# A change to a kernel

A Trainium2 kernel in Tile. Each change is traced through the code before it is run; then its result is given, and at the end why.

## The inputs

From the reference program:

~~~python
D_MODEL = 1024
BATCH = 1
SEQ = 512
DEPTH = 2
GRID_W = 64
CTX_LEN = 256
N_MIXERS = 2
N_CONV_LAYERS = (DEPTH + 1) // 2
N_ATTN_LAYERS = DEPTH // 2
CONV_WIDTH = 31
HEAD_DIM = 64
N_HEADS = D_MODEL // HEAD_DIM
N_KV_HEADS = N_HEADS // 4
GQA_GROUP = N_HEADS // N_KV_HEADS
QKV_DIM = (N_HEADS + 2 * N_KV_HEADS) * HEAD_DIM
WINDOW = 128
BLOCK = 128
ROPE_BASE = 10000.0
D_FF = 2816
FFN_CONV_WIDTH = 3
EPS = 1e-6
NEG = -1e30
DEPTH_2 = 1
MIX_WIDTH = D_MODEL
ATTN_HEADS = 6
ATTN_KV_HEADS = 2
ATTN_GROUP = ATTN_HEADS // ATTN_KV_HEADS
ATTN_WIDTH = ATTN_HEADS * HEAD_DIM
ATTN_KV_WIDTH = ATTN_KV_HEADS * HEAD_DIM
BLOCK_Q = 128
N_BUCKETS = 32
MAX_EXACT = N_BUCKETS // 2
MAX_DISTANCE = WINDOW
RWKV_HEADS = 6
RWKV_HEAD_DIM = 64
RWKV_WIDTH = RWKV_HEADS * RWKV_HEAD_DIM
D_DECAY_LORA = 32
D_AAA_LORA = 32
D_MV_LORA = 16
D_GATE_LORA = 64
RWKV_SHIFT_COLS = 3 * RWKV_WIDTH + D_DECAY_LORA + D_AAA_LORA + D_GATE_LORA
MEM_TOKENS = 256
MEM_HEADS = 4
CONV_WIDTH_2 = 3
def setup_inputs(seed=0):
    out = dict(first_inputs(seed))
    for name, value in second_inputs(seed + 1).items():
        if name != "x":
            out[name + "_2"] = value
    return out
def setup_inputs(seed=0):
    import zlib
    import numpy as np
    out = dict(_drawn_inputs(seed))
    spreads = {}
    factors = {'norm1_g': 3.09,
     'conv_b_pw1': 8.0,
     'conv_b_dw': 4.605,
     'conv_ln_g': 2.749,
     'conv_ln_b': 7.936,
     'conv_b_pw2': 4.519,
     'attn_sink': 64.0,
     'ffn_b_dw': 4.151,
     'attn_q_norm_2': 5.678,
     'attn_k_norm_2': 5.225,
     'attn_sinks_2': 41.488,
     'rwkv_w2_2': 8.394,
     'rwkv_k_k_2': 26.946,
     'rwkv_ln_b_2': 33.91,
     'mem_norm_g_2': 6.989,
     'mem_q_norm_2': 8.0,
     'mem_k_norm_2': 8.0,
     'conv_b_2': 11.91,
     'rel_bias_2': 4.381,
     'rwkv_a2_2': 3.026,
     'rwkv_k_a_2': 4.545,
     'rwkv_ln_w_2': 6.387,
     'ffn_norm_g_2': 2.743}
    for name, (base, spread) in spreads.items():
        noise = np.random.default_rng([zlib.crc32(name.encode()), seed]).standard_normal(out[name].shape)
        drawn = base * np.exp(spread * noise) if base else spread * noise
        out[name] = jnp.asarray(drawn.astype(out[name].dtype))
    for name, factor in factors.items():
        out[name] = (out[name] * factor).astype(out[name].dtype)
    return out
~~~

## The kernel

This version passes the check below. Parts that the changes do not touch are left out, as marked.

~~~python
import math
from contextlib import ExitStack, contextmanager
import numpy as np
import concourse.bass as bass
import concourse.tile as tile
from concourse import mybir
F32 = mybir.dt.float32
F32R = mybir.dt.float32r
AF = mybir.ActivationFunctionType
ALU = mybir.AluOpType
AX = mybir.AxisListType
PSUM = bass.MemoryType.PSUM
D = 1024
KT = D // 128
SEQ = 512
# ... lines 16 to 40 left out
def build(tc, ins, out, stop=None, dbg=None):
# ... lines 42 to 44 left out
def _build(ctx, tc, ins, out, stop, dbg):
    nc = tc.nc
    pe, act, dve, pool, sp = nc.tensor, nc.scalar, nc.vector, nc.gpsimd, nc.sync
# ... lines 48 to 72 left out
    def ps(cols=512, tag="mm", parts=128):
        n = cur.turn.get(tag, 0)
        cur.turn[tag] = n + 1
        p, bufs = cur.tags[tag][n % len(cur.tags[tag])]
        return p.tile([parts, cols], F32, tag=tag, bufs=bufs, name=tag)
    def wk(cols, tag, bufs=1, dt=F32, parts=128, first=False):
        p, bufs = cur.sm, cur.bufs.get(tag, bufs)
        if cur.st and tag in ("cv", "u"):
            n = cur.turn.get(tag, 0)
            cur.turn[tag] = n + 1
            p, bufs = (cur.st, 2) if first or n % bufs < 2 else (p, bufs - 2)
        return p.tile([parts, cols], dt, tag=tag, bufs=bufs, name=tag)
# ... lines 85 to 87 left out
    sp.dma_start(out=vec, in_=ins["vecs"])
    ident = cst.tile([128, 128], F32, name="ident")
    sp.dma_start(out=ident, in_=ins["ident"])
# ... lines 91 to 99 left out
    def load_unit(src, u, cols=2048):
        raw = cur.wp.tile([128, 2048], F32, tag="raw", bufs=cur.raw, name="raw")
        sp.dma_start(out=raw[:, :cols], in_=src[u][:, :cols])
        return raw
    def split_w(raw, h, p=None):
# ... lines 105 to 109 left out
        hi = p.tile([128, 1024], F32R, tag="wh", bufs=n, name="wh")
        lo = p.tile([128, 1024], F32R, tag="wl", bufs=n, name="wl")
# ... lines 112 to 114 left out
    def first_up(wup):
        cur.nw, cur.early_w = 0, True
        raw = cur.wa.tile([128, 1024], F32, tag="raw", bufs=1, name="raw")
        sp.dma_start(out=raw, in_=wup[0][:, 0:1024])
        return split_w(raw, 0, cur.wa)
    def mm3(pieces, w, xs, first, last, mcol):
        whi, wlo = w
        xhi, xlo = xs
        c = slice(mcol, mcol + 128)
        for p, s in pieces:
            pe.matmul(p, whi[:, c], xhi[:, s], start=first, stop=False)
        for p, s in pieces:
            pe.matmul(p, whi[:, c], xlo[:, s], start=False, stop=False)
        for p, s in pieces:
            pe.matmul(p, wlo[:, c], xhi[:, s], start=False, stop=last)
# ... lines 130 to 132 left out
    def stats_R(tiles, T, pre=None):
        nt = T // 128
        S = None
        for k, row in enumerate(tiles):
            with early(k):
# ... lines 138 to 142 left out
                if S is None:
                    S = q
                else:
                    S2 = wk(T + 6, "u", 3, first=True)
                    dve.tensor_tensor(out=S2[:, :T], in0=S[:, :T], in1=q[:, :T], op=ALU.add)
                    S = S2
        pc = ps(nt, tag="aux")
# ... lines 150 to 152 left out
    def rstd_from(pc, nt, scale=1.0 / D, eps=eps_t):
# ... lines 154 to 160 left out
            pb = ps(n * 128, tag="aux")
# ... lines 162 to 164 left out
    def rms_R(tiles, T, R=None):
        pc, nt = stats_R(tiles, T)
# ... lines 167 to 173 left out
    def ffn(first, h, X, R, wup, wdn, fw, fb, T, shifted, g2, finish=None, CH=2, hook=None):
# ... lines 175 to 222 left out
        def up(j):
            cur.early_w = j < FT - 2
            if j:
                raw = load_unit(wup, j)
                ca = conv_in(j, split_w(raw, 0))
            else:
                ca = conv_in(j, first)
                raw = cur.wp.tile([128, 2048], F32, tag="raw", bufs=cur.raw, name="raw")
# ... lines 231 to 238 left out
        def down(fs):
# ... lines 240 to 245 left out
            for m in range(KT):
# ... lines 247 to 251 left out
                for i, (p, _) in enumerate(pieces):
                    hs = h[m][i]
# ... lines 254 to 288 left out
    def new_X(T=TOK + 2):
# ... lines 290 to 295 left out
        sp.dma_start(out=t, in_=ins["ada1"][cb, kp])
        return t
    def ada_pe(u, scp):
        g, k = divmod(u, KT)
        if k == 0:
            cur.ada = ps(512, tag="aux")
# ... lines 302 to 307 left out
        row = wk(512, "arow", 1)
        act.copy(out=row, in_=p)
        pc = ps(512, tag="aux")
# ... lines 311 to 316 left out
    def ada_dve(i, units):
        for cb in range(12):
            both = cb < 4
# ... lines 320 to 331 left out
            pc = ps(8, tag="aux")
# ... lines 333 to 342 left out
    def shift_cols(X, i, chunk, n=2):
# ... lines 344 to 352 left out
    NPE = (4, 4, 4, 4, 4, 4, 4, 5)
    ORD = (8, 'x', 9, 10, 'q', 11)
    LAT, CT = slice(0, SEQ), slice(SEQ, TOK)
    cur.raw, cur.w = 3, 3
# ... lines 357 to 360 left out
    with sub("a_x", "xp"), sub("a_w", "wp"), sub("a_s", "sm"):
# ... lines 362 to 372 left out
        S = None
        for k in range(KT):
# ... lines 375 to 377 left out
            if S is None:
                S = q
            else:
                S2 = wk(AW, "accp", 2)[:, 0:TOK]
                dve.tensor_tensor(out=S2, in0=S, in1=q, op=ALU.add)
                S = S2
        pc = ps(6)
# ... lines 385 to 401 left out
        X = new_X(TOK)
# ... lines 403 to 421 left out
        shifts, parts = {}, {}
        dwt = wk(512, "dwt")
        sp.dma_start(out=dwt, in_=ins["dwt"])
# ... lines 425 to 430 left out
        def pw1(j):
# ... lines 432 to 439 left out
            else:
                pC2 = pC
                raw = load_unit(ins["pw1"], j)
# ... lines 443 to 482 left out
        def dwconv(j, dg, which=(0, 1)):
            n, S, acc = NPE[j], shifts[j], parts[j]
# ... lines 485 to 501 left out
                p = ps(a.stop - a.start, tag="aux")
# ... lines 503 to 506 left out
        def sums(j, which=(0, 1), sq=None):
# ... lines 508 to 530 left out
        def norm_stats(i):
# ... lines 532 to 536 left out
            pt = ps(64 * n)
# ... lines 538 to 566 left out
        X = new_X(TOK)
        tiles = [(ps(512), ps(256)) for _ in range(3)]
# ... lines 569 to 583 left out
        for i, s in enumerate((LAT, CT)):
            for k in range(KT):
# ... lines 586 to 588 left out
                if i == 0 or k < 4:
                    for w, t in zip(ws2, tiles):
                        mm3([(t[i], s)], w, X[k], k == 0, k == KT - 1, k * 128)
        for w, t in zip(ws2, tiles):
            for k in range(4, KT):
                mm3([(t[1], CT)], w, X[k], False, k == KT - 1, k * 128)
# ... lines 595 to 599 left out
        for m in range(3, KT):
            t = (ps(512), ps(256))
            w, = pw2_weights((m,))
            for k in range(KT):
                mm3([(t[0], LAT), (t[1], CT)], w, X[k], k == 0, k == KT - 1, k * 128)
# ... lines 605 to 609 left out
    with sub("b_x", "xp", "right"), sub("b_a", "wa", "right"), sub("b_t", "st", "right"), sub("b_s", "sm", "right"), sub("b_g", "gt"), sub("b_w", "wp"):
        X = new_X()
        with early(0):
            shift_cols(X, 0, 3)
            gp = gain("gp20", "n2g0", 0, 4)
            first = first_up(ins["up0"])
# ... lines 616 to 621 left out
        def hook(j):
            for _ in range(48 * (j + 1) // (FT - 1) - 48 * j // (FT - 1)):
                next(steps, None)
        ffn(first, h, X, R, ins["up0"], ins["dn0"], "f0_w", "f0_b", TOK, True, [mod[0][:, 40:48, q] for q in range(2)], hook=hook)
        for _ in steps:
# ... lines 627 to 634 left out
    cur.raw, cur.w, cur.early_w = 2, 2, False
# ... lines 636 to 660 left out
    sp.dma_start(out=rope, in_=ins["rope"])
    mask = wk(640 + 512, "mask")
    sp.dma_start(out=mask, in_=ins["mask1"])
# ... lines 664 to 666 left out
    def proj(w, u):
# ... lines 668 to 675 left out
        act.copy(out=s2, in_=pa[:, 0:2])
        for n, (p, _, s) in enumerate(pieces):
            o = slice(256 * n, 256 * n + 256)
            dve.tensor_tensor(out=u[:, o], in0=p[:, 2:258] if n == 0 else p, in1=R[:, o], op=ALU.mult)
        for n, s in enumerate((slice(0, 512), slice(512, 768))):
            act.activation(out=u[:, s], in_=u[:, s], func=AF.Identity, bias=s2[:, n : n + 1])
    def rotate(u, sw):
        for b in range(4):
            sp.dma_start(out=sw[32 * b : 32 * b + 32], in_=u[32 * (b ^ 1) : 32 * (b ^ 1) + 32, :512])
# ... lines 685 to 689 left out
    def key_value(m):
        if m % 2 == 0:
            cur.raw2 = load_unit(ins["qkv"], m // 2)
        u = crk(TOK + 6, "u")[:, :TOK]
        proj(split_w(cur.raw2, m % 2), u)
        if m < 10:
            rotate(u, crk(TOK + 2, "cv")[:, :512])
            for i in range(2):
                g, r, o = 2 * (m - 8) + i, slice(64 * i, 64 * i + 64), slice(64 - 64 * i, 128 - 64 * i)
                act.activation(out=kh[g][r], in_=u[r], func=AF.Copy)
                dve.tensor_tensor(out=kl[g][r], in0=u[r], in1=kh[g][r], op=ALU.subtract)
                sp.dma_start(out=kh[g][o].bitcast(F32), in_=kh[g][r].bitcast(F32))
                sp.dma_start(out=kl[g][o].bitcast(F32), in_=kl[g][r].bitcast(F32))
        else:
            g = slice(2 * (m - 10), 2 * (m - 10) + 2)
            for t0, n in ((0, 4), (4, 2)):
                pt = ps(n * 128, tag="aux")
                for t in range(n):
                    pe.transpose(pt[:, t * 128 : (t + 1) * 128], u[:, (t0 + t) * 128 : (t0 + t + 1) * 128], ident)
                act.copy(out=va[:, t0 : t0 + n, g], in_=pt.rearrange("p (t g d) -> p t g d", t=n, g=2))
    def normed():
        for k in range(KT):
# ... lines 712 to 715 left out
            dve.scalar_tensor_tensor(out=XQ[k][1], in0=t, scalar=s, in1=XQ[k][0].bitcast(F32), op0=ALU.add, op1=ALU.subtract)
# ... lines 717 to 720 left out
    SBUF, PBUF = 8, 4
# ... lines 722 to 726 left out
    def queries(g):
        raw = load_unit(ins["qkv"], g)
        for j in range(2):
            u = cq.tile([128, 512], F32, tag="qu", bufs=2, name="qu")
            p = ps(512)
            gemm_up([(p, slice(0, 512))], split_w(raw, j), XQ)
            act.mul(out=u, in_=p, mul=-0.125)
            rotate(u, cq.tile([128, 512], F32, tag="sw", bufs=1, name="sw"))
            lo = cq.tile([128, 512], F32R, tag="ql", bufs=2, name="ql")
            q = [qp[g % 2].tile([128, 512], F32R, tag="qs", bufs=4, name="qs") for i in range(2)]
            for i in range(2):
                r = slice(64 * i, 64 * i + 64)
                act.activation(out=q[i][r], in_=u[r], func=AF.Copy)
            for i in range(2):
                r = slice(64 * i, 64 * i + 64)
                dve.tensor_tensor(out=lo[r], in0=u[r], in1=q[i][r], op=ALU.subtract)
                sp.dma_start(out=q[i][64 - 64 * i : 128 - 64 * i].bitcast(F32), in_=lo[r].bitcast(F32))
# ... lines 744 to 753 left out
    with sub("c_b", "oa"), sub("c_a", "sm", "right"), banks("c_p1", mm=1), banks("c_p2", sc=2), banks("c_p0", po=1), banks("c_p3", aux=2):
        qp[1] = cur.sm
        def attend(g, b):
# ... lines 757 to 763 left out
            for i in range(4):
# ... lines 765 to 772 left out
                P.append(s)
# ... lines 774 to 778 left out
            for i in range(4):
                pool.tensor_tensor(out=P[i][:, :W], in0=P[i][:, :W], in1=l4[:, i : i + 1].to_broadcast([128, W]), op=ALU.mult)
            po = ps(256, tag="po")
            keys = blocks + [4, 5]
            for n, t in enumerate(keys):
                pt = ps(512, tag="aux")
                for i in range(4):
                    pe.transpose(pt[:, i * 128 : (i + 1) * 128], P[i // 2 + i % 2 * 2][:, n * 128 : (n + 1) * 128], ident)
                p = wk(512, "p", 3)
                act.copy(out=p, in_=pt)
# ... lines 789 to 794 left out
            act.activation(out=oh, in_=o, func=AF.Copy)
            dve.tensor_tensor(out=ol, in0=o, in1=oh, op=ALU.subtract)
        def wo(g, cols=512, tags=("mm",)):
            raw = load_unit(ins["wo"], g)
            ws = [split_w(raw, 0), split_w(raw, 1)]
            for c0 in range(0, 512, cols):
                for m in range(KT):
                    t = tags[m % len(tags)]
                    p = (ps(512) if t == "mm" else ps(1024, tag="sc"))[:, 0:cols]
                    for i in range(2):
                        mm3([(p, slice(c0, c0 + cols))], ws[i], [x[:, i] for x in ob[g]], i == 0, i == 1, m * 128)
                    dve.scalar_tensor_tensor(out=hl[m][:, c0 : c0 + cols], in0=p, scalar=mod[1][:, 16 + m, 0:1], in1=hl[m][:, c0 : c0 + cols], op0=ALU.mult, op1=ALU.add)
                    cur.done[m] = tc.cur_priority
        for g in range(4):
            for b in range(4):
# ... lines 810 to 812 left out
                if (g, b) in WOP:
                    with tc.issue_after(cur.mark.ins) if WOI else ExitStack():
# ... lines 815 to 824 left out
    sp.dma_start(out=blk2, in_=ins["blk2"])
    def head_sums(pc, tiles, T):
        nt = T // 128
        for i, t in enumerate(tiles):
            q = wk(T + 2, "cv", 3)
            act.activation(out=q[:, :T], in_=t, func=AF.Square)
            for b in range(nt):
                c = (i * nt + b) * 2
                pe.matmul(pc[:, c : c + 2], q[:, b * 128 : (b + 1) * 128], blk2, start=True, stop=True)
    def head_bcast(r, i, T):
        nt = T // 128
        x = wk(T + 6, "u", 3)
        dve.tensor_copy(out=x[:, :T].rearrange("p (c d) -> p c d", d=64), in_=r[:, 2 * nt * i : 2 * nt * (i + 1)].unsqueeze(2).to_broadcast([128, 2 * nt, 64]))
        pb = ps(T, tag="aux")
        for b in range(nt):
            pe.transpose(pb[:, b * 128 : (b + 1) * 128], x[:, b * 128 : (b + 1) * 128], ident)
        return pb
    def head_norm(tiles, T, gains):
        n = 2 * len(tiles) * (T // 128)
        pc = ps(n, tag="aux")
        head_sums(pc, tiles, T)
        r = wk(48, "hr", 2)
        act.activation(out=r[:, :n], in_=pc, func=AF.Sqrt, scale=1.0 / 64, bias=eps_t)
        dve.reciprocal(out=r[:, :n], in_=r[:, :n])
        for i, t in enumerate(tiles):
            pb = head_bcast(r, i, T)
            dve.scalar_tensor_tensor(out=t, in0=pb, scalar=gains[i], in1=t, op0=ALU.mult, op1=ALU.mult)
    def stack_q(src, e, dst):
        r, o = slice(64 * e, 64 * e + 64), slice(64 - 64 * e, 128 - 64 * e)
        act.activation(out=dst[r], in_=src[r], func=AF.Copy)
        dve.tensor_tensor(out=dst[o], in0=src[r], in1=dst[r], op=ALU.subtract)
    def double_k(src, e, hi, lo):
        r = slice(64 * e, 64 * e + 64)
        for o in (slice(0, 64), slice(64, 128)):
            act.activation(out=hi[o], in_=src[r], func=AF.Copy)
        for o in (slice(0, 64), slice(64, 128)):
            dve.tensor_tensor(out=lo[o], in0=src[r], in1=hi[r], op=ALU.subtract)
    def token_v(src, nt, dst):
        pt = ps(nt * 128, tag="aux")
        for t in range(nt):
            pe.transpose(pt[:, t * 128 : (t + 1) * 128], src[:, t * 128 : (t + 1) * 128], ident)
        act.copy(out=dst, in_=pt.rearrange("p (t g d) -> p t g d", t=nt, g=2))
    hl1 = [[t] for t in hl]
    mkp = ctx.enter_context(ExitStack())
    mkv = mkp.enter_context(tc.tile_pool(name="mkv", bufs=1, side="right", reuse_waits="tile"))
# ... lines 870 to 873 left out
    cur.raw, cur.w = 3, 4
    with (sub("d_a", "wa"), sub("d_x", "xp"), sub("d_s", "sm"), sub("d_m", "mem"), sub("d_g", "gt"), sub("d_w", "wp"),
          banks("d_p2", aux=2), banks("d_p1", mm=3), banks("d_p0", mm=3)):
        X = new_X(SEQ + 2)
        with early(0):
            shift_cols(X, 1, 3, 1)
            gp = gain("gp21", "n2g1", 1, 4, 1)
            first = first_up(ins["up1"])
# ... lines 882 to 885 left out
        def memory():
            old, cur.sm = cur.sm, cur.mem
            mt = [wk(256, f"mt{k}") for k in range(KT)]
            for k in range(KT):
                sp.dma_start(out=mt[k], in_=ins["memT"][k])
# ... lines 891 to 893 left out
            pc, nt = stats_R([[t] for t in mt], 256)
            r = rstd_from(pc, nt)
            RM = wk(256, "RM")
            bcast_tokens(r, nt, RM)
            for m in range(4):
                if m % 2 == 0:
                    raw = load_unit(ins["mkv"], m // 2)
                p = ps(256)
                gemm_up([(p, slice(0, 256))], split_w(raw, m % 2), XM)
# ... lines 903 to 911 left out
        ffn(first, hl1, X, R, ins["up1"], ins["dn1"], "f1_w", "f1_b", SEQ, True, [mod[1][:, 40:48, 0]], hook=lambda j: memory() if j == MEMJ else None)
# ... lines 913 to 925 left out
    att.enter_context(banks("e_p2", aux=2))
    att.enter_context(banks("e_p1", sc=2, po=1, tr=1))
    cur.raw, cur.w, cur.early_w = 2, 2, False
    def tm(cols, tag, bufs, dt=F32):
        return mixp.tile([128, cols], dt, tag=tag, bufs=bufs, name=tag)
    def wa(cols, tag, bufs=1, dt=F32, parts=128):
        return cur.am.tile([parts, cols], dt, tag=tag, bufs=bufs, name=tag)
# ... lines 933 to 938 left out
    for i, n in enumerate(("qn", "mqn")):
# ... lines 940 to 942 left out
    sp.dma_start(out=oneh, in_=ins["onehot"])
    rb = wa(6, "rb", parts=33)
    dve.memset(rb[32:33], -1e30)
    sp.dma_start(out=rb[0:32], in_=ins["rel_bias"])
    scr = ctx.enter_context(tc.tile_pool(name="scr", bufs=1, space=bass.MemoryType.DRAM)).tile([128, 6 * 384], F32, name="scr")
    def relative_bias():
        for hh in range(6):
            pb = ps(384, tag=("po", "tr")[hh % 2])
            pe.matmul(pb, rb[:, hh : hh + 1].to_broadcast([33, 128]), oneh, start=True, stop=True)
            wide = tm(512, ("bt", "kt")[hh % 2], 1)[:, 0:384]
            act.copy(out=wide, in_=pb)
            sp.dma_start(out=scr[:, hh * 384 : (hh + 1) * 384], in_=wide)
        skew = bass.AP(tensor=scr.tensor, offset=scr.offset + 127, ap=[[6 * 384 - 1, 128], [384, 6], [1, 256]])
        sp.dma_start(out=bias, in_=skew)
    def soft_tail(P, l4, W):
        dve.reciprocal(out=l4[:, : len(P)], in_=l4[:, : len(P)])
        for i, s in enumerate(P):
            pool.tensor_tensor(out=s, in0=s, in1=l4[:, i : i + 1].to_broadcast([128, W]), op=ALU.mult)
        return P
    def soft_sink(qts, kt, masks, sinks, sink4, W):
# ... lines 963 to 965 left out
        for i in range(n):
# ... lines 967 to 973 left out
            P.append(s)
        dve.tensor_tensor(out=e4[:, :n], in0=sink4, in1=m4[:, :n], op=ALU.subtract)
# ... lines 976 to 978 left out
    def soft_plain(q, hi, lo):
        m4, n4, l4 = wa(4, "m4", 3), wa(4, "n4", 3), wa(4, "l4", 3)
        P = []
        for b0 in (0, 2):
            sc = ps(512, tag="sc")
            for b in range(2):
                qb, o = q[:, (b0 + b) * 128 : (b0 + b + 1) * 128], sc[:, b * 256 : (b + 1) * 256]
                pe.matmul(o, qb, hi, start=True, stop=False)
                pe.matmul(o, qb, lo, start=False, stop=True)
            dve.tensor_reduce(out=m4[:, b0 : b0 + 2], in_=sc.rearrange("p (b j) -> p b j", b=2), axis=AX.X, op=ALU.max)
            dve.tensor_scalar(out=n4[:, b0 : b0 + 2], in0=m4[:, b0 : b0 + 2], scalar1=-1.0, scalar2=None, op0=ALU.mult)
            for b in range(2):
                s = wa(256, "s", SBUF)
                act.activation(out=s, in_=sc[:, b * 256 : (b + 1) * 256], func=AF.Exp, bias=n4[:, b0 + b : b0 + b + 1], accum_out=l4[:, b0 + b : b0 + b + 1])
                P.append(s)
        return soft_tail(P, l4, 256)
    def transposed(P, j):
        n = 128 * len(P)
        pt = ps(n, tag="tr")
        for i, x in enumerate(P):
            pe.transpose(pt[:, i * 128 : (i + 1) * 128], x[:, j * 128 : (j + 1) * 128], ident)
        t = wa(512, "p", PBUF)[:, :n]
        act.copy(out=t, in_=pt)
        return t
    def memory_attention(i):
# ... lines 1004 to 1009 left out
        act.copy(out=oa[3 + i], in_=po)
    def sliding_attention(b):
# ... lines 1012 to 1015 left out
        for g in range(2):
            hs = [3 * g + i for i in range(3)]
            P += soft_sink([qa[x][:, c] for x in hs], (kah[g][:, k0 : k0 + W], kal[g][:, k0 : k0 + W]), [bias[:, x, 256 - W :] for x in hs], [V("sink2", x) for x in hs], V("sink2", 3 * g, 3), W)
# ... lines 1019 to 1021 left out
        for g, parts in ((0, ((0, slice(0, 256)), (1, slice(0, 128)))), (1, ((1, slice(128, 384)), (0, slice(256, 384))))):
            for j in range(nt):
                for e, s in parts:
                    pe.matmul(po[64 * e : 64 * e + 64, s], vaa[:, k0 // 128 + j, g], p[j][e][:, s], start=j == 0, stop=j == nt - 1)
        for i in range(3):
            act.copy(out=oa[i][:, c], in_=po[:, i * 128 : (i + 1) * 128])
    E05 = float(np.exp(np.float32(-0.5)))
# ... lines 1029 to 1032 left out
    def v4(x):
        return x.rearrange("p (t c) -> p t c", t=4)
    def prep(i):
        o = B()
        mm = "mm" if i else "aux"
# ... lines 1038 to 1053 left out
        pool.tensor_tensor(out=sw, in0=L, in1=sw, op=ALU.subtract)
# ... lines 1055 to 1057 left out
        act.copy(out=o.lend, in_=lam[:, 63:512:64])
# ... lines 1059 to 1062 left out
        pc = ps(8, tag="aux")
        for b in range(4):
            pe.matmul(pc[:, 2 * b : 2 * b + 2], q[:, b * 128 : (b + 1) * 128], blk2, start=True, stop=True)
        rn = tm(8, "rn", 2)
        act.activation(out=rn, in_=pc, func=AF.Sqrt)
# ... lines 1068 to 1070 left out
        dve.tensor_copy(out=x.rearrange("p (c d) -> p c d", d=64), in_=rn.unsqueeze(2).to_broadcast([128, 8, 64]))
        pb = ps(512, tag="aux")
        for b in range(4):
            pe.transpose(pb[:, b * 128 : (b + 1) * 128], x[:, b * 128 : (b + 1) * 128], ident)
        kkn = q
        dve.scalar_tensor_tensor(out=kkn, in0=pb, scalar=V("k_k", i), in1=k, op0=ALU.mult, op1=ALU.mult)
        o.AR = AR = tp(1024, "AR").rearrange("p (t s c) -> p t s c", t=4, s=2)
        dve.tensor_tensor(out=AR[:, :, 0], in0=v4(kkn), in1=v4(sw), op=ALU.mult)
        pool.tensor_tensor(out=AR[:, :, 1], in0=v4(r), in1=v4(lam), op=ALU.mult)
# ... lines 1080 to 1091 left out
        o.RH = RH = tp(1024, "RH").rearrange("p (t e c) -> p t e c", t=4, e=2)
        o.BT, o.KT, o.VT = [tp(512, n, "q") for n in ("BT", "KT", "VT")]
        for n, (src, dst) in enumerate(((AR, None), (bt, o.BT), (kt, o.KT), (v, o.VT))):
            pt = ps(512, tag="aux")
            for b in range(4):
                pe.transpose(pt[:, b * 128 : (b + 1) * 128], src[:, b, 0] if dst is None else src[:, b * 128 : (b + 1) * 128], ident)
            if dst is None:
                act.copy(out=RH[:, :, :, 0:64], in_=pt.rearrange("p (t e c) -> p t e c", t=4, e=2))
            else:
                act.copy(out=dst, in_=pt)
        return o
    cur.bufs = {"u": 4, "cv": 4}
    with sub("e_x", "xp"), sub("e_w", "wp"), sub("e_t", "sm"):
        X = new_X(SEQ)
# ... lines 1106 to 1108 left out
        pc, _ = stats_R(hl1, SEQ)
        r1 = rstd_from(pc, 4)
        pc, _ = stats_R(hl1, SEQ, V("fg", 0, 8))
        t = wk(4, "t4", 2)
        dve.tensor_tensor(out=t, in0=pc, in1=r1[:, :4], op=ALU.mult)
# ... lines 1114 to 1120 left out
        def shifted(u, m, dst):
            d = wk(514, "cv", 3)
            pool.tensor_tensor(out=d[:, :512], in0=u[:, 0:512], in1=u[:, 1:513], op=ALU.subtract)
# ... lines 1124 to 1126 left out
        def product(n):
            raw = cur.wp.tile([128, 1024], F32, tag="raw", bufs=cur.raw, name="raw")
            sp.dma_start(out=raw, in_=ins["w_in"][n])
            products[n] = ps(512, tag=ETAG[n] if n < len(ETAG) else "mm")
            gemm_up([(products[n], slice(0, 512))], split_w(raw, 0), X)
        for n in range(len(ETAG)):
            product(n)
        for n, (name, i) in enumerate(order):
# ... lines 1135 to 1140 left out
            if name in ("l", "r", "k", "v"):
                pool.memset(u[:, 0:1], 0.0)
                dve.tensor_tensor(out=u[:, 1:513], in0=p, in1=R, op=ALU.mult)
            else:
                u = u[:, 0:512]
                dve.tensor_tensor(out=u, in0=p, in1=R, op=ALU.mult)
            if name in ("l", "r", "k", "v"):
                shifted(u, {"r": 0, "k": 3, "v": 6, "l": 9}[name] + i, lora if name == "l" else rkv[name][i])
                if n == PREPN:
                    sp.dma_start(out=rc1, in_=ins["rwc"][:, 0:640])
                    lw = tm(384, "lw", 1)
# ... lines 1152 to 1162 stand in the diff
                continue
            if name == "va":
                token_v(u, 4, vaa)
            else:
                head_norm([u], 512, [V("kn") if name == "ka" else gq[:, 0:1] if name == "qa" else gq[:, 1:2]])
                for e in range(2):
                    if name == "ka":
                        double_k(u, e, kah[e], kal[e])
                    else:
                        stack_q(u, e, (qa if name == "qa" else qm)[2 * i + e])
# ... lines 1173 to 1189 left out
    mix.enter_context(sub("f_p", "sm"))
    prp = cur.sm
    st = [first_prep, None, None]
    att.close()
    mix.enter_context(sub("e_r", "sm"))
    mix.enter_context(banks("r_p0", mm=2, aux=2))
    mix.enter_context(banks("r_p1", rw=RW, **({"wo": 1} if RW == 3 else {})))
    obh, obl = [[mixp.tile([128, 512], F32R, tag=f"{n}{i}", name=f"ob{n}{i}") for i in range(3)] for n in "rk"]
    def ftmp():
        return wk(512, "f", 4)
# ... lines 1200 to 1275 stand in the diff
                cr, b = hs[n % 2], n // 2
                pz, px = pzx[n % 2][hr, b * 64 : b * 64 + 64], pzx[n % 2][hr, 256 + b * 64 : 320 + b * 64]
                vc = slice(b * 128 + 64 * e, b * 128 + 64 * e + 64)
                pe.matmul(pz, G[e][cr, b, 0:64], o.BT[cr, vc], start=True, stop=True)
# ... lines 1280 to 1288 stand in the diff
        S = ftmp()
        XS = ftmp()
        for q in range(2):
            dve.tensor_tensor(out=half(XS, q), in0=pzx[q][:, 256:512].rearrange("p (b c) -> p b c", b=4), in1=lend[:, q::2].unsqueeze(2).to_broadcast([128, 4, 64]), op=ALU.mult)
        act.copy(out=S[:, 64:128], in_=XS[:, 0:64])
        for n in range(1, 7):
            p = ps(64, tag="aux")
# ... lines 1296 to 1315 stand in the diff
        q = ftmp()
        act.activation(out=q, in_=y, func=AF.Square)
        pc = ps(8, tag="aux")
        for b in range(4):
            pe.matmul(pc[:, 2 * b : 2 * b + 2], q[:, b * 128 : (b + 1) * 128], blk2, start=True, stop=True)
        rn = wk(8, "rn", 2)
        act.activation(out=rn, in_=pc, func=AF.Sqrt, scale=1.0 / 64, bias=gn_t)
        dve.reciprocal(out=rn, in_=rn)
        x = ftmp()
        dve.tensor_copy(out=x.rearrange("p (c d) -> p c d", d=64), in_=rn.unsqueeze(2).to_broadcast([128, 8, 64]))
        pb = ps(512, tag="aux")
        for b in range(4):
            pe.transpose(pb[:, b * 128 : (b + 1) * 128], x[:, b * 128 : (b + 1) * 128], ident)
# ... lines 1329 to 1333 left out
        act.activation(out=obh[i], in_=y, func=AF.Copy)
        dve.tensor_tensor(out=obl[i], in0=y, in1=obh[i], op=ALU.subtract)
        if stop == "f":
            dump(f"ob{i}", y)
    def w_out_attention():
        xs = []
        for k in range(5):
            xs.append((wk(512, "oh", 5, F32R), tm(512, "of", 5, F32R) if k else wk(512, "ol", 1, F32R)))
            act.activation(out=xs[k][0], in_=oa[k], func=AF.Copy)
            dve.tensor_tensor(out=xs[k][1], in0=oa[k], in1=xs[k][0], op=ALU.subtract)
        for m in range(KT):
            raw, hi, lo = wk(640, "wr"), wk(640, "wh", dt=F32R), wk(640, "wl", dt=F32R)
            sp.dma_start(out=raw, in_=ins["w_oa"][m])
            act.activation(out=hi, in_=raw, func=AF.Copy)
            dve.tensor_tensor(out=lo, in0=raw, in1=hi, op=ALU.subtract)
            p = ps(512, tag="wo")
            for k in range(5):
# ... lines 1351 to 1370 stand in the diff
        w_out_attention()
    grams(0, st[0])
    for l in range(5):
        level(st[0], l)
    st[1] = prep(1)
    grams(1, st[1])
    finish(0, st[0])
    st[2] = prep(2)
    for l in range(5):
        level(st[1], l)
# ... lines 1381 to 1393 left out
    cur.raw, cur.w = 3, 4
    with (sub("g_a", "wa"), sub("g_x", "xp"), sub("g_t", "st"), sub("g_s", "sm"), sub("g_g", "gt"), sub("g_w", "wp"),
          banks("g_p2", aux=2), banks("g_p1", mm=2), banks("g_p0", mm=4)):
        X = new_X(SEQ)
        with early(0):
            first = first_up(ins["up2"])
# ... lines 1400 to 1403 left out
        ffn(first, hl1, X, R, ins["up2"], ins["dn2"], "f2_w", "f2_b", SEQ, False, None, finish=lambda m: sp.dma_start(out=out[m], in_=hl[m]))
def _cols(v):
    return np.asarray(v).reshape(-1, 128).T
# ... lines 1407 to 1411 left out
def _rope():
    t = np.arange(SEQ)
    inv = np.float32(10000.0) ** (-np.arange(16, dtype=np.float32) / np.float32(16))
    ang = np.concatenate([(t // 64).astype(np.float32)[:, None] * inv, (t % 64).astype(np.float32)[:, None] * inv], axis=1).T
    c, s = np.cos(ang), np.sin(ang)
    return np.concatenate([np.concatenate([c] * 4), np.concatenate([-s, s] * 2)], axis=1).astype(np.float32)
def _mask1():
    q, k = np.arange(128)[:, None], np.arange(128)[None, :]
    prev = np.where(q - (k - 128) <= 128, 0.0, 1e30)
    nxt = np.where(k + 128 - q <= 128, 0.0, 1e30)
    z = np.zeros((128, 128))
    return np.concatenate([prev, z, nxt, z, z, prev, z, z, z], axis=1).astype(np.float32)
def _onehot():
    d = 255 - np.arange(384)
    f = np.maximum(d, 1).astype(np.float32)
    large = 16 + (np.log(f / np.float32(16)) / np.float32(math.log(8.0)) * np.float32(16)).astype(np.int32)
    bucket = np.where(d < 16, d, np.minimum(large, 31))
    valid = (d >= 0) & (d < 128)
# ... lines 1430 to 1441 stand in the diff
    two = lambda v: np.concatenate([v, v]).reshape(128, 1)
    rep = lambda v: np.broadcast_to(v.reshape(1, -1), (128, v.size))
    f3 = lambda w: np.concatenate([_cols(w[t]) for t in range(3)], axis=1)
    vec = {
        "c": np.concatenate([_cols(a["c"][0]), _cols(a["c_ctx"])], axis=1), "ada_b0": _cols(a["ada_b"][0]), "ada_b1": _cols(a["ada_b"][1]),
        "n1g0": _cols(a["norm1_g"][0]), "n1g1": _cols(a["norm1_g"][1]), "n2g0": _cols(a["norm2_g"][0]), "n2g1": _cols(a["norm2_g"][1]),
        "fg": _cols(a["final_g"]), "b_pw1": _cols(a["conv_b_pw1"][0]),
        "b_dw": _cols(a["conv_b_dw"][0]), "ln_g": _cols(a["conv_ln_g"][0]), "ln_b": _cols(a["conv_ln_b"][0]), "b_pw2": _cols(a["conv_b_pw2"][0]),
        "f0_w": f3(a["ffn_w_dw"][0]), "f0_b": _cols(a["ffn_b_dw"][0]), "f1_w": f3(a["ffn_w_dw"][1]), "f1_b": _cols(a["ffn_b_dw"][1]),
        "mix_g": _cols(a["mix_norm_g_2"][0]), "mem_g": _cols(a["mem_norm_g_2"][0]), "ffn_g": _cols(a["ffn_norm_g_2"][0]),
# ... lines 1452 to 1458 left out
    p = {"vecs": np.concatenate([vec[n].reshape(128, -1) for n, _ in _VECS], axis=1)}
    t = np.pad(a["conv_w_dw"][0], ((0, 1), (0, 0)))
    p["dwt"] = np.concatenate([t.reshape(8, 4, 8, 4, 32).transpose(4, 1, 2, 3, 0).reshape(128, 256), t.reshape(32, 8, 128).transpose(2, 1, 0).reshape(128, 256)], axis=1)
    p["ident"] = np.eye(128, dtype=np.float32)
    p["xT"] = np.concatenate([a["x"][0], a["ctx"][0]], axis=0).T.reshape(KT, 128, TOK)
    p["rwc"] = _rwkv_consts()
    p["lora2"] = np.concatenate([a["rwkv_w2_2"][0], a["rwkv_a2_2"][0], a["rwkv_g2_2"][0]], axis=0)
    t = a["w_out_2"][0].reshape(KT, 128, 1024)
    p["w_ob"] = t[3:6]
    p["w_oa"] = t[[0, 1, 2, 6, 7]].reshape(5, 128, KT, 128).transpose(2, 1, 0, 3).reshape(KT, 128, 640)
    p["blk2"] = np.repeat(np.eye(2, dtype=np.float32), 64, axis=0)
# ... lines 1470 to 1482 left out
    p["pw1"] = np.concatenate([t[:8], t[8:]], axis=2)
    p["pw2"] = _pairs(_mtiles(a["conv_w_pw2"][0]))
    for n, w in (("up0", a["ffn_w_up"][0]), ("up1", a["ffn_w_up"][1]), ("up2", a["w_up_2"][0])):
        t = _mtiles(w)
        p[n] = np.concatenate([t[:FT], t[FT:]], axis=2)
    for n, w in (("dn0", a["ffn_w_down"][0]), ("dn1", a["ffn_w_down"][1]), ("dn2", a["w_down_2"][0])):
        p[n] = _pairs(w.reshape(FT, 128, 1024))
    return {k: np.ascontiguousarray(v) for k, v in p.items()}
def kernel(**inputs):
# ... lines 1492 to 1495 left out
    ins = {k: nc.dram_tensor(f"in_{k}", v.shape, mybir.dt.from_np(v.dtype), kind="ExternalInput").ap() for k, v in arrays.items()}
    out = nc.dram_tensor("out", (KT, 128, SEQ), F32, kind="ExternalOutput").ap()
    with tile.TileContext(nc, schedule_with_timeline_sim=True) as tc:
        build(tc, ins, out)
    r = run_bass_kernel_spmd(nc, [{f"in_{k}": v for k, v in arrays.items()}], core_ids=[0])
    got = r.results[0]["out"]
    return np.ascontiguousarray(got.reshape(D, SEQ).T)[None]
~~~

## The check

Each version is built for the chip and then run in the instruction-level simulator with its race detector on. The run must end, and the outputs must be finite and agree with the reference within bounds. A version can fail by a data race, a semaphore race, a deadlock, NaN or inf, wrong values, a read of memory that it has not written, or a refusal by the build. The simulator fills memory that was never written with NaN and refuses most reads of bytes that still belong to an earlier tile. Tile gives a tile its slot at its first write; tiles of one tag take their slots in the order in which the code first writes them, while other ready work may be reordered; a deadlock over slots is found when the kernel is built.

## Change 1, to the kernel above

~~~diff
--- before.py
+++ after.py
@@ -1152,11 +1152,11 @@
                     sp.dma_start(out=lw, in_=ins["lora2"])
                     first_prep = prep(0)
                     rc = []
-                    for c, w in ((640, 512), (1152, 448), (1600, 384)):
+                    for c, w in ((640, 512), (1152, 192)):
                         rc.append(tmp()[:, :w])
                         sp.dma_start(out=rc[-1], in_=ins["rwc"][:, c : c + w])
-                    m4k, eye64, pair = rc[0], rc[1][:, 0:64], rc[1][:, 64:192]
-                    lev = [rc[1][:, 192 + 128 * i : 320 + 128 * i] for i in range(2)] + [rc[2][:, 128 * i : 128 * i + 128] for i in range(3)]
+                    m4k, eye64, pair = rc[0][:, 0:256], rc[0][:, 256:320], rc[0][:, 320:384]
+                    lev = [rc[0][:, 384 + 64 * i : 448 + 64 * i] for i in range(2)] + [rc[1][:, 64 * i : 64 * i + 64] for i in range(3)]
                 if name == "l":
                     act.activation(out=lora[0:32], in_=lora[0:32], func=AF.Tanh)
                     act.activation(out=lora[64:128], in_=lora[64:128], func=AF.Sigmoid)
@@ -1200,76 +1200,76 @@
     def rw():
         return ps(512, tag="rw")
     def nmt(dt=F32):
-        return wk(512, "NM", 18, dt=dt)
+        return wk(1024, "NM", 9, dt=dt)
+    hs = [slice(0, 64), slice(64, 128)]
+    bq = [(b, hs[q], slice(b * 64, b * 64 + 64)) for b in range(4) for q in range(2)]
+    def c4(x):
+        return x.rearrange("p (b c) -> p b c", c=64)
     def grams(i, o):
         o.NM, o.X, o.XT = [], [], []
         for e in range(2):
-            hr = slice(64 * e, 64 * e + 64)
-            NM = []
-            XT = wk(512, f"XT{e}", 3)
-            pk = ps(256, tag="aux")
+            hr = hs[e]
+            nm = nmt()
+            NM = nm.rearrange("p (b m c) -> p b m c", b=4, m=4)
             for b in range(4):
-                c = slice(b * 128, (b + 1) * 128)
                 if b % 2 == 0:
                     p2 = ps(512)
                 p = p2[:, b % 2 * 256 : b % 2 * 256 + 256]
                 for x, s in ((o.kt, 0), (o.bt, 128)):
                     for q in range(2):
                         ch = slice(b * 128 + 64 * q, b * 128 + 64 * q + 64)
-                        pe.matmul(p[64 * q : 64 * q + 64, s : s + 128], x[hr, ch], o.AR[hr, b, :, 64 * q : 64 * q + 64], start=True, stop=True)
-                nm = nmt()
-                both = p.rearrange("p (m c) -> p m c", c=64).unsqueeze(2).to_broadcast([128, 4, 2, 64])
-                dve.tensor_tensor(out=nm.rearrange("p (m q c) -> p m q c", m=4, q=2), in0=both, in1=m4k.rearrange("p (m q c) -> p m q c", m=4, q=2), op=ALU.mult)
-                pool.tensor_tensor(out=nm[:, 256:384], in0=nm[:, 256:384], in1=ident, op=ALU.add)
-                pool.tensor_tensor(out=XT[:, c], in0=nm[:, 256:384], in1=pair, op=ALU.mult)
-                pe.matmul(pk[:, b * 64 : (b + 1) * 64], nm[:, 0:128], o.VT[:, b * 128 + 64 * e : b * 128 + 64 * e + 64], start=True, stop=True)
-                NM.append(nm)
-            X = wk(512, f"X{e}", 2)
-            pt = rw()
-            for b in range(4):
-                pe.transpose(pt[:, b * 128 : (b + 1) * 128], XT[:, b * 128 : (b + 1) * 128], ident)
+                        pe.matmul(p[hs[q], s : s + 128], x[hr, ch], o.AR[hr, b, :, 64 * q : 64 * q + 64], start=True, stop=True)
+                if b % 2:
+                    dve.tensor_tensor(out=nm[:, b * 256 - 256 : b * 256 + 256].rearrange("p (b x) -> p b x", b=2), in0=p2.rearrange("p (b x) -> p b x", b=2),
+                                      in1=m4k.unsqueeze(1).to_broadcast([128, 2, 256]), op=ALU.mult)
+            pool.tensor_tensor(out=NM[:, :, 2], in0=NM[:, :, 2], in1=eye64.unsqueeze(1).to_broadcast([128, 4, 64]), op=ALU.add)
+            XT = wk(256, f"XT{e}", 3)
+            pool.tensor_tensor(out=c4(XT), in0=NM[:, :, 2], in1=pair.unsqueeze(1).to_broadcast([128, 4, 64]), op=ALU.mult)
+            pk = ps(256, tag="aux")
+            for b, r, c in bq:
+                pe.matmul(pk[r, c], NM[r, b, 0], o.VT[r, b * 128 + 64 * e : b * 128 + 64 * e + 64], start=True, stop=True)
+            X = wk(256, f"X{e}", 2)
+            pt = rw()[:, 0:256]
+            for b, r, c in bq:
+                pe.matmul(pt[r, c], XT[r, c], ident[r, r], start=True, stop=True)
             act.copy(out=X, in_=pt)
-            act.copy(out=o.RH[:, :, e, 64:128], in_=pk.rearrange("p (t c) -> p t c", t=4))
+            act.copy(out=o.RH[:, :, e, 64:128], in_=c4(pk))
             o.NM.append(NM)
             o.X.append(X)
             o.XT.append(XT)
     def level(o, l):
         for e in range(2):
             X, XT, NM = o.X[e], o.XT[e], o.NM[e]
-            T = wk(512, f"T{e}", 2)
-            p = rw()
-            for b in range(4):
-                c = slice(b * 128, (b + 1) * 128)
-                pe.matmul(p[:, c], NM[b][:, 256:384], X[:, c], start=True, stop=True)
-            dve.tensor_tensor(out=v4(T), in0=v4(p), in1=lev[l].unsqueeze(1).to_broadcast([128, 4, 128]), op=ALU.mult)
+            T = wk(256, f"T{e}", 2)
+            p = rw()[:, 0:256]
+            for b, r, c in bq:
+                pe.matmul(p[r, c], NM[r, b, 2], X[r, c], start=True, stop=True)
+            dve.tensor_tensor(out=c4(T), in0=c4(p), in1=lev[l].unsqueeze(1).to_broadcast([128, 4, 64]), op=ALU.mult)
             if l < 4:
-                p = rw()
-                for b in range(4):
-                    c = slice(b * 128, (b + 1) * 128)
-                    pe.matmul(p[:, c], XT[:, c], T[:, c], start=True, stop=True)
-                o.X[e] = wk(512, f"X{e}", 2)
+                p = rw()[:, 0:256]
+                for b, r, c in bq:
+                    pe.matmul(p[r, c], XT[r, c], T[r, c], start=True, stop=True)
+                o.X[e] = wk(256, f"X{e}", 2)
                 act.copy(out=o.X[e], in_=p)
-            p = rw()
-            for b in range(4):
-                c = slice(b * 128, (b + 1) * 128)
-                pe.matmul(p[:, c], T[:, c], XT[:, c], start=True, stop=True)
-            o.XT[e] = wk(512, f"XT{e}", 3)
+            p = rw()[:, 0:256]
+            for b, r, c in bq:
+                pe.matmul(p[r, c], T[r, c], XT[r, c], start=True, stop=True)
+            o.XT[e] = wk(256, f"XT{e}", 3)
             dve.tensor_copy(out=o.XT[e], in_=p)
     def finish(i, o):
         G = []
         for e in range(2):
             p = rw()
-            for b in range(4):
-                pe.matmul(p[:, b * 128 : (b + 1) * 128], o.XT[e][:, b * 128 : (b + 1) * 128], o.RH[:, b, e], start=True, stop=True)
-            g = wk(512, f"T{e}", 2)
+            for b, r, c in bq:
+                pe.matmul(p[r, b * 128 : (b + 1) * 128], o.XT[e][r, c], o.RH[r, b, e], start=True, stop=True)
+            g = wk(512, f"G{e}", 1)
             act.mul(out=g, in_=p, mul=-1.0)
             G.append(v4(g))
-        hs = [slice(0, 64), slice(64, 128)]
-        pq, pzx = ps(512), [ps(512), ps(512)]
-        for b in range(4):
-            c = slice(b * 128, (b + 1) * 128)
+        half = lambda x, q: x.rearrange("p (b q c) -> p b q c", b=4, q=2)[:, :, q]
+        pq, pzx = [rw()[:, 0:256] for _ in range(2)], [ps(512), ps(512)]
+        for n, (b, r, c) in enumerate(bq):
             for e in range(2):
-                pe.matmul(pq[hs[e], c], G[e][:, b, 0:64], o.NM[e][b][:, 384:512], start=True, stop=True)
+                pe.matmul(pq[n % 2][hs[e], c], G[e][r, b, 0:64], o.NM[e][r, b, 3], start=True, stop=True)
         for e in range(2):
             hr = hs[e]
             for n in range(8):
@@ -1280,9 +1280,9 @@
                 pe.matmul(px, o.BT[cr, vc], G[e][cr, b, 64:128], start=True, stop=False)
                 pe.matmul(px, o.KT[cr, vc], o.VT[cr, vc], start=False, stop=True)
         QT = ftmp()
-        dve.tensor_tensor(out=v4(QT), in0=v4(pq), in1=o.AR[:, :, 1], op=ALU.add)
+        for q in range(2):
+            dve.tensor_tensor(out=half(QT, q), in0=c4(pq[q]), in1=o.AR[:, :, 1, 64 * q : 64 * q + 64], op=ALU.add)
         AT = ftmp()
-        half = lambda x, q: x.rearrange("p (b q c) -> p b q c", b=4, q=2)[:, :, q]
         for q in range(2):
             dve.tensor_tensor(out=half(AT, q), in0=pzx[q][:, 0:256].rearrange("p (b c) -> p b c", b=4), in1=eye64.unsqueeze(1).to_broadcast([128, 4, 64]), op=ALU.add)
         lend = o.lend
@@ -1296,20 +1296,20 @@
             for e in range(2):
                 pe.matmul(p[hs[e]], AT[hs[e], n * 64 : n * 64 + 64], S[hs[e], n * 64 : n * 64 + 64], start=True, stop=True)
             dve.scalar_tensor_tensor(out=S[:, n * 64 + 64 : n * 64 + 128], in0=p, scalar=lend[:, n : n + 1], in1=XS[:, n * 64 : n * 64 + 64], op0=ALU.mult, op1=ALU.add)
-        py = ps(512)
-        for b in range(4):
-            c = slice(b * 128, (b + 1) * 128)
+        py = [ps(256) for _ in range(2)]
+        for n, (b, r, c) in enumerate(bq):
             for e in range(2):
-                pe.matmul(py[hs[e], c], G[e][:, b, 64:128], o.NM[e][b][:, 384:512], start=True, stop=False)
+                pe.matmul(py[n % 2][hs[e], c], G[e][r, b, 64:128], o.NM[e][r, b, 3], start=True, stop=False)
             for e in range(2):
-                pe.matmul(py[hs[e], c], o.VT[:, b * 128 + 64 * e : b * 128 + 64 * e + 64], o.NM[e][b][:, 128:256], start=False, stop=False)
-            for n in (2 * b, 2 * b + 1):
-                nn = slice(n * 64, n * 64 + 64)
-                for e in range(2):
-                    if n > 0:
-                        pe.matmul(py[hs[e], nn], S[hs[e], nn], QT[hs[e], nn], start=False, stop=n % 2 == 1)
+                pe.matmul(py[n % 2][hs[e], c], o.VT[r, b * 128 + 64 * e : b * 128 + 64 * e + 64], o.NM[e][r, b, 1], start=False, stop=True)
         y = ftmp()
-        act.copy(out=y, in_=py)
+        for q in range(2):
+            act.copy(out=half(y, q), in_=c4(py[q]))
+        pc = rw()
+        for n in range(1, 8):
+            for e in range(2):
+                pe.matmul(pc[hs[e], n * 64 : n * 64 + 64], S[hs[e], n * 64 : n * 64 + 64], QT[hs[e], n * 64 : n * 64 + 64], start=True, stop=True)
+        dve.tensor_tensor(out=y[:, 64:512], in0=pc[:, 64:512], in1=y[:, 64:512], op=ALU.add)
         pm = ps(512)
         pe.matmul(pm, blk1, y, start=True, stop=True)
         dve.scalar_tensor_tensor(out=y, in0=pm, scalar=-1.0 / 64, in1=y, op0=ALU.mult, op1=ALU.add)
@@ -1351,20 +1351,16 @@
                 mm3([(p, slice(0, 512))], (hi, lo), xs[k], k == 0, k == 4, k * 128)
             dve.tensor_tensor(out=hl[m], in0=p, in1=hl[m], op=ALU.add)
     def w_out(n, x):
-        hi, lo = [], []
-        for c in range(2):
-            raw = nmt()
-            sp.dma_start(out=raw, in_=ins["w_ob"][n][:, c * 512 : (c + 1) * 512])
-            hi.append(nmt(F32R))
-            lo.append(nmt(F32R))
-            act.activation(out=hi[c], in_=raw, func=AF.Copy)
-            dve.tensor_tensor(out=lo[c], in0=raw, in1=hi[c], op=ALU.subtract)
+        raw, hi, lo = nmt(), nmt(F32R), nmt(F32R)
+        sp.dma_start(out=raw, in_=ins["w_ob"][n])
+        act.activation(out=hi, in_=raw, func=AF.Copy)
+        dve.tensor_tensor(out=lo, in0=raw, in1=hi, op=ALU.subtract)
         return hi, lo, x
     def w_out_add(parts):
         for m in range(KT):
             p = ps(512)
             for i, (hi, lo, x) in enumerate(parts):
-                mm3([(p, slice(0, 512))], (hi[m // 4], lo[m // 4]), x, i == 0, i == len(parts) - 1, m % 4 * 128)
+                mm3([(p, slice(0, 512))], (hi, lo), x, i == 0, i == len(parts) - 1, m * 128)
             dve.tensor_tensor(out=hl[m], in0=p, in1=hl[m], op=ALU.add)
             cur.done[m] = tc.cur_priority
     with tc.high_priority(offset=WPRI):
@@ -1430,12 +1426,11 @@
     return np.concatenate([(bucket[None] == np.arange(32)[:, None]) & valid[None], ~valid[None]]).astype(np.float32)
 def _rwkv_consts():
     i, j = np.arange(128)[:, None], np.arange(128)[None, :]
-    same = i // 64 == j // 64
-    su, iu = same & (i < j), same & (i <= j)
-    parts = [np.broadcast_to(np.arange(512)[None] % 64 != 0, (128, 512)), same, su, iu, su, iu, np.concatenate([np.eye(64)] * 2)]
-    parts.append(np.eye(128) - ((i // 2 == j // 2) & (i < j)))
+    parts = [np.broadcast_to(np.arange(512)[None] % 64 != 0, (128, 512)), i // 64 == j // 64]
+    i, j = np.arange(128)[:, None] % 64, np.arange(64)[None, :]
+    parts += [i < j, i <= j, i < j, i <= j, i == j, (i == j) * 1 - ((i // 2 == j // 2) & (i < j))]
     for s in (2, 4, 8, 16, 32):
-        parts.append(np.eye(128) - ((i // (2 * s) == j // (2 * s)) & (i % (2 * s) >= s) & (j % (2 * s) < s)))
+        parts.append((i == j) * 1 - ((i // (2 * s) == j // (2 * s)) & (i % (2 * s) >= s) & (j % (2 * s) < s)))
     return np.concatenate([np.asarray(p, np.float32) for p in parts], axis=1)
 def _pack(i):
     a = {k: np.asarray(v) for k, v in i.items()}
~~~

### Trace

1. The hunks, in order.
- Constants load: `rc` becomes two DMAs, 512 columns from 640 and 192 from 1152; new slices `m4k`, `eye64`, `pair`, `lev`.
- `nmt`: tag "NM" goes from 18×512 to 9×1024; new `hs`, `bq`, `c4`.
- `grams`: one `nm` per e; `XT`, `X` 256 wide; `pk`, `pt` written by 64×64 matmuls at `[r, c]`.
- `level`: `T`, `X`, `XT` 256 wide; matmuls at `p[r, c]`.
- `finish` head: new tag `G{e}` bufs 1; `pq` becomes two "rw" tiles.
- `QT` add split by q; `half` moved up.
- `py` becomes two "mm" tiles of 256; the S·QT term moves to a new `pc = rw()`.
- `w_out`: three `nmt` of 1024; `mcol = m * 128`.
- `_rwkv_consts`: 64-wide masks.

2. Constant columns. 512 + 128 = 640 for `rc1`, unchanged. Then four masks 640..896, identity 896..960, pair 960..1024, five levels 1024..1344. `rc[0]` holds 640..1152: `m4k` 0:256, `eye64` 256:320, `pair` 320:384, `lev[0..1]` 384:448 and 448:512. `rc[1]` holds 1152..1344: `lev[2..4]` at 0, 64, 128. The second DMA ends at 1344, the width of the array. `(i == j) * 1 - bool` is integer minus bool and evaluates.

3. `grams` values. `p[hs[q], s:s+128]` holds (m, c) with m = kt·AR0, kt·AR1, bt·AR0, bt·AR1, masks `<`, `<=`, `<`, `<=`, the old su, iu, su, iu. At b=1 the DVE writes `nm[:, 0:512]` from all of `p2`; at b=3 `nm[:, 512:1024]`. All 1024 columns are written before `NM[:, :, 2]` is read. The old `nm` was block-diagonal in q, so a K=128 product equals two K=64 products on `hs[q]`. `pk[r, c]` uses `NM[r, b, 0]` (old `0:128`) with `VT[r, …]`. `pt[r, c] = XT[r, c].T @ ident[r, r]`, and `ident[64:128, 64:128]` is I64, so the transpose holds. lhsT and rhs start on the same partition in every case.

4. Do the `bq` matmuls conflict in a bank? `bq` alternates r = 0:64 and 64:128, so consecutive matmuls come from row tiles 0 and 64 into one PSUM tile. This holds for `pk`, `pt`, the three `level` products and the first `finish` product. The Trainium skill, PSUM — Partial Sum Buffer, quotes the vendor that different row tiles may not reach one bank at once, and measured the error for one bank × quadrant. Here row tile 0 writes partitions 0:64 (quadrants 0, 1) and row tile 64 writes 64:128 (quadrants 2, 3). No quadrant is shared between row tiles. The unchanged lines `pe.matmul(p[hs[e]], AT[hs[e], …], S[hs[e], …])` already put this diagonal pair through the detector in one tile. A whole-bank rule would flag them, and that version passes, so the detector's rule is narrower than the whole bank.

5. Off-diagonal writes. `pq[n % 2][hs[e], c]` with operands on `r`: n = 2b+q, so n%2 = q. Tile `pq[0]` receives only row tile 0 and `pq[1]` only row tile 64, with both column tiles in each. `py[n % 2]` is split the same way, and both its matmuls use `r`. The S·QT matmul has row tile `hs[e]`, which would mix with row tile q in `py`; it goes instead to `pc`, diagonal `hs[e]`. In `p2`, row tile `hs[e]` is fixed per tile. No tile gets two row tiles on one quadrant.

6. Written-bits in `py`. For n=0: start on 0:64 columns 0:64, start on 64:128 (other quadrants), then both accumulating matmuls. For n=2, `py[0]` columns 64:128: the start clears the bank's bits, but the n=0 groups are closed, and matmuls on TensorE run in program order. n=7 closes `py[1]` columns 192:256. Every other new matmul is `start=True, stop=True`, which overwrites its own region and leaves neighbouring data intact.

7. `finish` values. `half(QT, q)` at (b, c) takes `pq[q]` plus `AR[:, b, 1, 64q + c]`: token column b·128+64q+c, as before. `half(y, 0)` and `half(y, 1)` cover all 512 columns. `pc` is written for n = 1..7, columns 64:512, on both halves, and only `pc[:, 64:512]` is read. `S[:, 64:128]` comes from the copy, and 128:512 from n = 1..6. `S[:, 0:64]` is never read. The DVE add has one PSUM input. The later `pc = ps(8, tag="aux")` rebinds after that read.

8. "mm" slots, `mm=2`. The order in the printed lines is `pzx[0]`, `pzx[1]`, `py[0]`, `py[1]`, `pm`. `pzx` is released after the `AT` and `XS` reads, which need nothing from `py`. `py[0]` and `py[1]` can both be live until the two copies, for which 2 slots are enough. `pm` waits for those copies, and `y` precedes it anyway. The old code allocated three at once; the new code needs fewer. In `grams(1)`, traced just before, each `p2` is freed by its DVE multiply into `nm`, which needs an NM slot (step 10).

9. "rw" slots. The value of `RW` is left out; the printed line names 3 as a case. In `finish`: G product e=0, e=1, `pq[0]`, `pq[1]`, `pc`. The G products free after `act.mul`. Both `pq` tiles are live until the `QT` adds, so two slots suffice. `pc` depends on `QT`, which is written by the readers of `pq`. If tiles rotate over fixed slots, `pq[0]` and `pq[1]` are consecutive and still distinct. `st[1]` levels come later in the code and only wait.

10. SBUF tags. NM: old 8 tiles per `grams` of 18, new 2 of 9; old 6 per `w_out`, new 3. Two `grams` live take 4 of 9 against 16 of 18. Three `w_out` keep 6 hi/lo tiles, plus a transient raw: 7, and with one `grams` live 9. The old count there was 12 + 1 + 8 > 18, so demand relative to the slots has not grown. Bytes are 9×4096 = 18×2048 = 36864. Per e, XT saves 3 KiB, X 2 KiB and T 2 KiB, and G adds 2 KiB, so the total falls by 10 KiB. `G{e}` with bufs 1: `finish(1)` writes it after the `py` matmuls of `finish(0)` release it, and those need nothing from `finish(1)`. XT bufs 3: `XT0` of st[0] is read at the start of `finish(0)`, unchanged in count.

11. Operands. The GpSimd ops touch only SBUF (`NM`, `eye64`, `pair`, `XT`), all on 128 partitions from 0, and Tile orders the add before the multiply. Each DVE op has one PSUM input, or SBUF inputs from partition 0. `ins["w_ob"][n]` is [128, 1024], matching `raw`; `m * 128` reaches 896:1024.

12. Weighing. No fault is certain. The riskiest access is the alternating row tiles in one bank (`pk`, `pt`, `level`). It is closed by the output being `[r, c]`, the same half as the operands, while the crossing cases use `pq[n % 2]` and `py[n % 2]`. The remaining risks are a bank conflict under a stricter check and the unseen `RW` and call order. The forecast is a pass.

Verdict before the run: it passes the check (chance of passing: 77 in 100).

### Result

The version passed the check. It also gave the right result on a Trainium2 chip.

## Why change 1 passed

A near version failed with a data race:

~~~text
PsumBankConflict: PSUM bank conflict (core 0): PE WRITE(mm_17179) and the earlier PE WRITE(mm_17179) both use PSUM bank 1, partitions 0-31, and nothing orders them: the earlier instruction is PE instruction #10143 and engine PE is only synchronized with PE instructions through #10140. PSUM collision: two Tensor Engine matmuls from different row tiles (stationary operands at SBUF partitions 0 and 64, tiling mode 64x64) write the same PSUM bank quadrant (partitions 0-63 and 0-63) without ordering. The PE array runs different row tiles of one tiling mode concurrently; on trn2 this is NRT error 1004 (PSUM_COLLISION) at 4 or more fp32 columns per matmul and silently wrong sums at 1-2 columns.
[cut]
~~~

From that version to this one (the hunks that bear on the fault; one other is left out):

~~~diff
--- before.py
+++ after.py
@@ -1266,8 +1266,9 @@
             act.mul(out=g, in_=p, mul=-1.0)
             G.append(v4(g))
-        pq, pzx = ps(512), [ps(512), ps(512)]
-        for b, r, _ in bq:
+        half = lambda x, q: x.rearrange("p (b q c) -> p b q c", b=4, q=2)[:, :, q]
+        pq, pzx = [rw()[:, 0:256] for _ in range(2)], [ps(512), ps(512)]
+        for n, (b, r, c) in enumerate(bq):
             for e in range(2):
-                pe.matmul(pq[hs[e], b * 128 + r.start : b * 128 + r.stop], G[e][r, b, 0:64], o.NM[e][r, b, 3], start=True, stop=True)
+                pe.matmul(pq[n % 2][hs[e], c], G[e][r, b, 0:64], o.NM[e][r, b, 3], start=True, stop=True)
         for e in range(2):
             hr = hs[e]
@@ -1296,16 +1297,18 @@
                 pe.matmul(p[hs[e]], AT[hs[e], n * 64 : n * 64 + 64], S[hs[e], n * 64 : n * 64 + 64], start=True, stop=True)
             dve.scalar_tensor_tensor(out=S[:, n * 64 + 64 : n * 64 + 128], in0=p, scalar=lend[:, n : n + 1], in1=XS[:, n * 64 : n * 64 + 64], op0=ALU.mult, op1=ALU.add)
-        py = ps(512)
-        for n, (b, r, _) in enumerate(bq):
-            nn = slice(n * 64, n * 64 + 64)
+        py = [ps(256) for _ in range(2)]
+        for n, (b, r, c) in enumerate(bq):
             for e in range(2):
-                pe.matmul(py[hs[e], nn], G[e][r, b, 64:128], o.NM[e][r, b, 3], start=True, stop=False)
+                pe.matmul(py[n % 2][hs[e], c], G[e][r, b, 64:128], o.NM[e][r, b, 3], start=True, stop=False)
             for e in range(2):
-                pe.matmul(py[hs[e], nn], o.VT[r, b * 128 + 64 * e : b * 128 + 64 * e + 64], o.NM[e][r, b, 1], start=False, stop=n == 0)
+                pe.matmul(py[n % 2][hs[e], c], o.VT[r, b * 128 + 64 * e : b * 128 + 64 * e + 64], o.NM[e][r, b, 1], start=False, stop=True)
+        y = ftmp()
+        for q in range(2):
+            act.copy(out=half(y, q), in_=c4(py[q]))
+        pc = rw()
+        for n in range(1, 8):
             for e in range(2):
-                if n > 0:
-                    pe.matmul(py[hs[e], nn], S[hs[e], nn], QT[hs[e], nn], start=False, stop=True)
-        y = ftmp()
-        act.copy(out=y, in_=py)
+                pe.matmul(pc[hs[e], n * 64 : n * 64 + 64], S[hs[e], n * 64 : n * 64 + 64], QT[hs[e], n * 64 : n * 64 + 64], start=True, stop=True)
+        dve.tensor_tensor(out=y[:, 64:512], in0=pc[:, 64:512], in1=y[:, 64:512], op=ALU.add)
         pm = ps(512)
         pe.matmul(pm, blk1, y, start=True, stop=True)
~~~

The change replaces K=128 block-diagonal products by K=64 products, so operands start at partition 0 or 64: two row tiles. The rule comes from the message: matmuls of different row tiles of one tiling mode run concurrently and must not write the same bank quadrant unordered. The Trainium skill, PSUM — Partial Sum Buffer, measured that collision per bank × quadrant; its vendor quote is wider, the whole bank. The `[r, c]` outputs of `pk`, `pt` and `level` share a bank between row tiles on disjoint quadrants, and the chip run gave the right result with them.

The exposed place is `finish`, where operands sit on `r` and the output on `hs[e]`. The near version wrote `pq[hs[e], …]` into one `ps(512)`, so `r` = 0:64 and `r` = 64:128 both reached partitions 0-63, as the message describes. Its single `py` had the same mix, plus the `S[hs[e], nn]` term. The message gives only the name `mm_17179`, which fits both `pq` and `py`, each a `ps(512)` of tag "mm" in the near version; the diff splits both.

Here `pq[n % 2]` and `py[n % 2]` give each `r` its own tile, and the S·QT term moves to `pc = rw()`, where operands and output share `hs[e]`. Before the change, `G[e][:, b, 0:64]` spanned all 128 partitions, so `pq` saw one row tile.

The trace in hindsight. Step 5 decided it: it tied `n % 2` to the row tile in `pq` and `py`, and gave the reason for `pc`. Step 8 holds one false sentence, "The old code allocated three at once; the new code needs fewer". A tile takes its slot at its first write, and the old `pq` was freed by the `QT` add, so both versions get by with 2 "mm" slots, which can hold `pzx[0]` with `pzx[1]` in each, and now also `py[0]` with `py[1]`. Step 4 inferred the quadrant rule from passing lines; the near version's message states it. Step 9 rested on the left-out `RW`, and step 10 on the left-out `w_out` calls; the pass settles that neither "rw" nor "NM" deadlocks over slots.

To carry over. When a change cuts K=128 matmuls into K=64 ones on partitions 0 and 64, list for each PSUM tile the operand start partition against the output partitions. Where two row tiles of one tiling mode reach the same output quadrant of one bank, check that something orders them or that they go to separate PSUM tiles.
